# A change to a kernel

A Trainium2 kernel in raw Bass. Each change is traced through the code before it is run; then its result is given, and at the end why.

## The inputs

From the reference program:

~~~python
D_MODEL = 1024
BATCH = 1
SEQ = 256
DEPTH = 2
HEAD_DIM = 64
DIL_PAIRS = ((128, 1), (512, 4), (2048, 16))
N_DIL_GROUPS = len(DIL_PAIRS)
DIL_HEADS_PER_GROUP = 4
DIL_HEADS = N_DIL_GROUPS * DIL_HEADS_PER_GROUP
SB_HEADS = 4
DIL_WIDTH = DIL_HEADS * HEAD_DIM
SB_WIDTH = SB_HEADS * HEAD_DIM
DIL_OUT_WIDTH = DIL_HEADS_PER_GROUP * HEAD_DIM
N_BRANCHES = 2
IN_COLS = 3 * DIL_WIDTH + 3 * SB_WIDTH + N_BRANCHES * D_MODEL
D_FF = 2816
CONV_WIDTH = 3
ROPE_THETA = 500000.0
ROPE_DIM = HEAD_DIM // 4
Q_BLOCK = 128
NORM_EPS = 1e-5
MAX_POS_OFFSET = 4096
MASK_VALUE = -1e30
CHUNK = 64
N_MEM = 256
EPS = 1e-6
NEG_INF = -1e30
H_A = 8
DH_A = 64
D_LAT = 128
H_IDX = 8
DH_IDX = 64
TOPK_MAX = 256
H_B = 4
DH_B = 64
H_C = 16
H_C_KV = 2
G_C = H_C // H_C_KV
DH_C = 64
WINDOW = 128
WIN_CHUNKS = WINDOW // CHUNK
BAND = (WIN_CHUNKS + 1) * CHUNK
H_X = 4
DH_X = 64
D_FF_2 = 4 * D_MODEL
N_BUCKETS = 32
MAX_DIST = 1024
H_BIAS = H_A + H_B + H_C
N_EVEN = (DEPTH + 1) // 2
N_ODD = DEPTH // 2
def setup_inputs(seed=0):
    out = dict(first_inputs(seed))
    for name, value in second_inputs(seed + 1).items():
        if name != "x":
            out[name + "_2"] = value
    return out
def setup_inputs(seed=0):
    import zlib
    import numpy as np
    out = dict(_drawn_inputs(seed))
    spreads = {}
    factors = {'od_sinks_2': 8.0}
    for name, (base, spread) in spreads.items():
        noise = np.random.default_rng([zlib.crc32(name.encode()), seed]).standard_normal(out[name].shape)
        drawn = base * np.exp(spread * noise) if base else spread * noise
        out[name] = __import__('jax').numpy.asarray(drawn.astype(out[name].dtype))
    for name, factor in factors.items():
        out[name] = (out[name] * factor).astype(out[name].dtype)
    return out
~~~

## The kernel

This version passes the check below. Parts that the changes do not touch are left out, as marked.

~~~python
from contextlib import ExitStack
import concourse.bass as bass
import numpy as np
from concourse import mybir
F32 = mybir.dt.float32
F32R = mybir.dt.float32r
BF16 = mybir.dt.bfloat16
I32 = mybir.dt.int32
ALU = mybir.AluOpType
ACT = mybir.ActivationFunctionType
AX = mybir.AxisListType
P = 128
# ... lines 13 to 17 left out
HD = 64
# ... lines 19 to 48 left out
SCALE = HD ** -0.5
# ... lines 50 to 59 left out
C_ID, C_SBM, C_ADM, C_HOT, C_INV, C_ONE, C_TRI = 0, 128, 512, 768, 1280, 1288, 1416
# ... lines 61 to 165 left out
def build_network(nc, a, out):
    plan = Plan()
    at = 0
# ... lines 169 to 225 left out
    with ExitStack() as ctx:
# ... lines 227 to 242 left out
        work = sb("work", [P, 4608])
# ... lines 244 to 258 left out
        ps = ctx.enter_context(nc.psum_tensor("ps", [P, 8, 512], F32))
        band_dram = nc.dram_tensor("band", [NBIAS, BAND_SKEW * (PITCH + 1) + PITCH], F32, kind="Internal").ap()
        ident = cst[:, C_ID:C_ID + P]
# ... lines 262 to 269 left out
        cand = region[:, 7040:7296], work[:, 2560:2816]
        up_a, up_as, up_b = (work[:, 512 * i:512 * i + 512] for i in range(3))
        rstd_row = work[:, 1536:1536 + SEQ]
        low_part = work[:, 4096:4608]
        cv = work[:, 2048:2560]
        sl = work[:, 2560:3072]
        ut = work[:, 3072:3584]
        junk = work[:, 3072:4096]
        junk2 = qT[:, 0:8, :].rearrange("p b n -> p (b n)")
        junk_act = work[:, 0:2048].rearrange("p (i n) -> p i n", i=4)
        ystep = work[:, 2048:4096].rearrange("p (t n) -> p t n", t=TT)
        rt = work[:, 0:1536].rearrange("p (i t h d) -> p i t h d", i=4, t=TT, h=24)
        turned_in = o_nat[:].rearrange("p t (k n) -> p (t k) n", n=SEQ)
        sum_rows = work[:, 1024:1024 + 2 * P]
        band_rows = gain_b[0:NBIAS, 0:BAND_W]
        uk_nat = work[:, 0:512].rearrange("p (b n) -> p b n", b=4)
        ukT = work[:, 512:1024].rearrange("p (b n) -> p b n", b=4)
        uv = work[:, 1024:1536]
        kdup = work[:, 1536:2048]
# ... lines 289 to 355 left out
        at_x = sem("at_x")
        at_joint = sem("at_joint")
        at_ya = sem("at_ya")
        at_yd = sem("at_yd")
        at_o = sem("at_o")
# ... lines 361 to 438 left out
        def dilated_units():
            us = []
            for qt in range(TT):
                nk = P * (qt + 1)
                for h in range(HG):
                    parts, pv = [], []
                    for g in range(NG):
# ... lines 446 to 448 left out
                        pv += [proj[:, s, 1536 + i * HD:1536 + i * HD + HD] for s in range(qt + 1)]
# ... lines 450 to 474 left out
        def dsa_heads():
            hs = []
            for i in range(HA):
                b = half(i)
                hs.append((lambda qt, i=i, b=b: qT[b:b + 64, 8 + i // 2, qt * P:qt * P + P],
                           lambda nk, i=i, b=b: qT[b:b + 64, 12 + i // 2, 0:nk], causal, band_of(i),
                           lambda s, i=i: proj[:, s, HD * i:HD * i + HD], 2 * HB + i, out_beside(i), True))
            return hs
        def odd_heads():
            hs = []
            for i in range(HC):
                b, kv = half(i), i // 8
                hs.append((lambda qt, i=i, b=b: qT[b:b + 64, i // 2, qt * P:qt * P + P],
                           lambda nk, kv=kv, b=b: qT[b:b + 64, 8 + kv, 0:nk], causal, band_of(i),
                           lambda s, kv=kv: proj[:, s, 1152 + HD * kv:1152 + HD * kv + HD], i, out_columns(i), False))
            return hs
        def cross_heads():
            hs = []
            for i in range(HX):
                b = half(i)
                hs.append((lambda qt, i=i, b=b: qT[b:b + 64, i // 2, qt * P:qt * P + P],
                           lambda nk, i=i, b=b: qT[b:b + 64, 2 + i // 2, 0:nk], lambda qt: SEQ, lambda qt, nk: None,
                           lambda s, i=i: kvn[:, s, 256 + HD * i:256 + HD * i + HD], i, lambda qt, i=i: (6 + qt, P * (i // 2)), False))
            return hs
        stages = []
        for l in range(DEPTH):
            stages.append((("dil", l), dilated_units()))
        for l in range(DEPTH):
            if l % 2 == 0:
                heads = even_heads() + dsa_heads()
            else:
                heads = odd_heads()
            us = [head_unit(qt, *h) for j in range(0, len(heads), 2) for qt in range(TT) for h in heads[j:j + 2]]
            stages.append((("even" if l % 2 == 0 else "odd", l), us))
            stages.append((("cross", l), [head_unit(qt, *h) for qt in range(TT) for h in cross_heads()]))
        first_unit, n_units = {}, 0
        units_of = {}
        for k, us in stages:
            for d in us:
                d["wide"] = us[-1]["w"] > SEQ
                d["narrow"] = d["wide"] and d["w"] < 512
                d["deep"] = k[0] == "cross"
# ... lines 517 to 522 stand in the diff
            n_units += len(us)
        copied_by = []
        n_copies = {"dve": 0, "act": 0}
        for k, us in stages:
            for i, d in enumerate(us):
                if d["wide"]:
                    eng = ("dve", "act")[i % 2] if i < len(us) - 1 else "dve"
                elif k[0] == "even":
                    eng = "act" if d["joint"] or d["qt"] else "dve"
                else:
                    eng = (("dve", "dve", "dve", "act") if d["deep"] else ("act", "dve", "dve", "dve"))[i // 2 % 4]
                n_copies[eng] += d["wide"] or i % (4 if d["joint"] else 2) == 0
                copied_by.append((eng, n_copies[eng]))
        n_joint = 2 * HB * TT // 2
        low_by_pool = sorted([2 * plan.jobs["w1", l, 1][0] + h for l in range(DEPTH) for h in range(2)] +
                             [2 * plan.jobs["wo", l][0] + 1 for l in range(DEPTH)] + [2 * plan.jobs["w1", l, 0][0] for l in range(DEPTH)])
        def wait_lo(eng, m):
            if m in low_by_pool:
                eng.wait_ge(lo_pool, low_by_pool.index(m) + 1)
            else:
                eng.wait_ge(lo_done, m + 1 - sum(k < m for k in low_by_pool))
        def wait_copied(eng, u):
            by, n = copied_by[u]
            eng.wait_ge(at_yd if by == "dve" else at_ya, n)
        x_after, total = {}, 0
        for key in [k for l in range(DEPTH) for k in (("mix", l), ("ffn", l))] + [("final", 0)] + \
                [k for l in range(DEPTH) for k in (("y2", l), ("yx", l), ("ym", l))]:
            total += 2 * TT if key[0] in ("yx", "final") else 3 if key[0] in ("y2", "ym") else 2
            x_after[key] = total
        def x_count(what, l=0):
            return x_after[what, l]
        by_columns = [k for l in range(DEPTH) for k in (("pa", l), ("down", l, NFB - 1))]
        by_columns += [("w2", l, NMB - 1) for l in range(DEPTH)]
        def wait_product(eng, key, tt, c=1):
            if c == 0 and key in by_columns:
                eng.wait_ge(cols_out, TT * by_columns.index(key) + tt + 1)
            else:
                eng.wait_ge(pe_out, 4 * plan.jobs[key][-1] + 3 + tt)
        def wait_cross_out(eng, l, tt, c):
            if tt == c == 1:
                eng.wait_ge(pe_out, 4 * plan.jobs["wo", l][0] + 4)
            else:
                eng.wait_ge(wo_out, 3 * l + 2 * tt + c + 1)
        def gate_bank(c, tt):
            return ((7, 6), (5, 4), (7, 5), (7, 7))[c][tt]
        def gates_taken(l, c, tt):
            return TT * (NGC * l + c) + tt + 1
        def heads_split(i, last):
            return {4: 15, 5: 15, 6: 15, 7: last}.get(i, 10 + i)
        def wait_turned(eng, n, f=1):
            eng.wait_ge(pe_out, 4 * n + 3 + f)
# ... lines 574 to 597 left out
        def sbk(h):
            return work[:, 3072 + 384 * h:3072 + 384 * (h + 1)]
        def sba(h):
            return work[:, 1536 + 384 * h:1536 + 384 * (h + 1)]
        def sbh(h):
            return mhi[:].rearrange("p b n -> p (b n)")[:, 384 * h:384 * (h + 1)]
        def sbl(h):
            return mlo[:].rearrange("p b n -> p (b n)")[:, 384 * h:384 * (h + 1)]
        def sbz(h):
            return work[:, 384 * h:384 * (h + 1)]
        def kdup2(tt, kv):
            return kdup[:, (2 * tt + kv) * P:(2 * tt + kv + 1) * P]
        def step_of(first, u, d):
            if d["pair"] is not None:
                at = 768 * (d["pair"] % 4) + d["at"]
                return work[:, at:at + d["w"]]
            at = first + (384 * (u % 4) if d["narrow"] else 768 * (u % 2) if d["wide"] else SEQ * (u % 4))
            return work[:, at:at + d["w"]]
        def slot_free(i):
            return 0 if i < 4 else 2 if i == 4 else i - 1
        def scores_of(u, d):
            if d["narrow"]:
                return ps[:, u % 4, 0:d["w"]]
            if d["wide"]:
                return ps[:, 2 * (u % 2):2 * (u % 2) + 2, :].rearrange("p b n -> p (b n)")[:, 0:d["w"]]
            if d["deep"]:
                return ps[:, d["bank"], 0:d["w"]]
            if d["pair"] is not None:
                wide_banks = (6, 2) if d["pair"] < 5 else (7, 3) if d["pair"] < 7 else (3, 6)
                return ps[:, (wide_banks if d["qt"] else (0, 1))[u % 2], 0:d["w"]]
            if d["columns"]:
                return ps[:, ((0, 1), (7, 3))[u // 2 % 2][u % 2], 0:d["w"]]
            return ps[:, u % 2, 0:d["w"]]
        def scores_pair(d):
            return ps[:, d["bank"]:d["bank"] + 2, 0:SEQ]
        def turned(u, d):
            if d["narrow"]:
                return scores_of(u, d)
            if d["wide"]:
                return ps[:, 4:6, :].rearrange("p b n -> p (b n)")[:, 0:d["w"]]
            if d["joint"]:
# ... lines 639 to 649 stand in the diff
                at = 3072 + (384 * (u % 4) if d["narrow"] else 768 * (u % 2))
                return work[:, at:at + d["w"]]
            at = 3072 + 512 * (u // 2 % 3)
            if d["joint"]:
                at = 3072 + 3 * P * d["pair"]
# ... lines 655 to 660 stand in the diff
            return work[:, at:at + d["w"]]
        def bank_of(key):
            if key[0] == "qk2" and key[2] in (2, 3):
                return 2
            if key[0] == "qkx" and key[2] == 2:
                return 5
            if key[0] == "ox":
                return 2 + key[2]
            if key[0] == "y1" and key[2] == "b":
                return 6
            if key[0] == "o2" and key[1] % 2 and key[2] < 2:
                return (2, 0)[key[2]]
            if key[0] == "o2" and key[1] % 2 == 0 and key[2] >= 2:
                return (6, 2)[key[2] - 2]
            if key[0] == "xm":
                return ((4, 5, 0, 1), (0, 1, 2, 3))[key[2]][key[3]]
            if key[0] == "xx":
                return (4, 5, 0, 1)[key[2]]
            return 4 + plan.groups[key] % 2
        def odd_heads_at(g):
            return o_nat[:, g // 2, 512 * (g % 2):512 * (g % 2) + 512]
        def odd_spread(g):
            at = (1024, 2560)[g % 2]
            return work[:, at:at + 512]
        def dsa_heads_at(g):
            return o_nat[:, g, 0:512]
        def dsa_spread_at(g):
            return work[:, 768 * g:768 * g + 512]
        def pair_free(s):
            return 0 if s < 4 else 8 if s == 4 else 4 * (s - 1)
        def dsa_slots(g):
            return slice(2 * HB + 4 * g, 2 * HB + 4 * g + 4)
        def index_banks(key):
            _, _, qt, g = key
            t = qt * (HA // 2) + g
            return bank_of(key), (6, 7, 6, 7, 6, 7, 7, 0)[t]
# ... lines 697 to 706 left out
        def group_ready(eng, key):
            eng.wait_ge(pe_grp, plan.groups[key] + 1)
        @block.sync
        def _(sp):
            x_src = a["x"][0].rearrange("(t p) d -> p t d", p=P)
            first, second = plan.chunks[0][2], plan.chunks[1][2]
            h = HALF
            sp.dma_start(raw[:, 0, 0:512], first[:, 0:512]).then_inc(first_block_in, 16)
            sp.dma_start(turned_in[:, 1:4, :], a["x_turned"][:, 1:4, :]).then_inc(x_mid_turned_in, 16)
            sp.dma_start(raw[:, 0, 512:h], first[:, 512:h]).then_inc(first_half_in, 16)
            sp.dma_start(raw[:, 0, h:CH], first[:, h:CH]).then_inc(landed[0], 16)
# ... lines 718 to 721 left out
            for n in range(2, NCH):
# ... lines 723 to 725 left out
                if n == RAW + 2:
# ... lines 727 to 729 left out
                    sp.dma_start(work[0:NBUCKET, 3840:3840 + NBIAS], a["rel_bias_table_2"]).then_inc(rows_in, 16)
                    sp.dma_start(ident, a["cst"][:, C_ID:C_ID + P]).then_inc(ident_in, 16)
# ... lines 732 to 748 left out
        def _(pool):
# ... lines 750 to 780 left out
            def spread_shares(l):
                pool.wait_ge(share_ready, l + 1)
                nc.gpsimd.tensor_copy(spread.rearrange("p (t h d) -> p t h d", t=TT, h=HG), rden[:, :, 0:HG].unsqueeze(3).to_broadcast([P, TT, HG, HD])
# ... lines 784 to 832 left out
            for l in range(DEPTH):
# ... lines 834 to 837 left out
                if l % 2 == 0:
# ... lines 839 to 843 left out
                    def spread_shares(g):
                        pool.wait_ge(dsa_weights, 2 * (l // 2) + g + 1)
                        pool.wait_ge(at_x, first_unit["even", l] + 4 * (5 + g))
                        nc.gpsimd.tensor_copy(dsa_spread_at(g).rearrange("p (t h d) -> p t h d", t=TT, h=HG),
                                              rden[:, :, dsa_slots(g)].unsqueeze(3).to_broadcast([P, TT, HG, HD])).then_inc(dsa_spread, 1)
# ... lines 849 to 856 left out
                else:
                    n_odd = HG * (l // 2)
                    def spread_weights(g):
# ... lines 860 to 862 left out
                        nc.gpsimd.tensor_copy(odd_spread(g).rearrange("p (t h d) -> p t h d", t=TT, h=HG),
                                              rden[:, :, HG * g:HG * g + HG].unsqueeze(3).to_broadcast([P, TT, HG, HD])).then_inc(shares_spread, 1)
                    spread_weights(0)
                    spread_weights(1)
                    for g in range(2):
                        blk = slice(2 * g, 2 * g + 2)
# ... lines 869 to 872 left out
                for k, key in enumerate(("y2", "yx", "ym")):
# ... lines 874 to 878 left out
                    if key == "yx":
# ... lines 880 to 882 left out
                        for tt in range(TT):
                            pool.wait_ge(cross_weights, TT * l + tt + 1)
                            nc.gpsimd.tensor_copy(cross_spread_at(tt).rearrange("p (h d) -> p h d", h=HX),
                                                  rden[:, tt, 0:HX].unsqueeze(2).to_broadcast([P, HX, HD])).then_inc(cross_spread, 1)
# ... lines 887 to 904 left out
        def _(pe):
            def half_chunk(n, h, hi, lo, k0, outs, first, final, stream=None, at=(0, 0), middle=None):
# ... lines 907 to 914 left out
                if 0 < m < HL:
                    for tt in range(TT):
                        for k in range(kh):
                            kx, rows_ = k0 + h * kh + k, slice(tt * P, tt * P + P)
                            for c0, w, bank in outs[tt]:
                                for a_part in (hi, lo):
                                    nc.tensor.matmul(ps[:, bank, 0:w], a_part[:, kx, rows_], wh[:, k, c0:c0 + w],
                                                     start=first and h == 0 and k == 0 and a_part is hi, stop=False)
                    wait_lo(pe, m)
                    for tt in range(TT):
                        for k in range(kh):
                            kx, rows_ = k0 + h * kh + k, slice(tt * P, tt * P + P)
                            for c0, w, bank in outs[tt]:
                                mm = nc.tensor.matmul(ps[:, bank, 0:w], hi[:, kx, rows_], wl[:, k, c0:c0 + w], start=False,
# ... lines 929 to 933 left out
                for tt in range(TT):
                    rows_ = slice(tt * P, tt * P + P)
                    for k in range(kh):
                        kx = k0 + h * kh + k
                        for c0, w, bank in outs[tt]:
                            o = ps[:, bank, at[tt]:at[tt] + w]
                            nc.tensor.matmul(o, hi[:, kx, rows_], wh[:, k, c0:c0 + w], start=first and h == 0 and k == 0 and (tt == 0 or at[1] == 0),
# ... lines 941 to 943 left out
                        for c0, w, bank in outs[tt]:
                            o = ps[:, bank, at[tt]:at[tt] + w]
                            nc.tensor.matmul(o, hi[:, kx, rows_], wl[:, k, c0:c0 + w], start=False, stop=False)
                        for c0, w, bank in outs[tt]:
                            o = ps[:, bank, at[tt]:at[tt] + w]
                            mm = nc.tensor.matmul(o, lo[:, kx, rows_], wh[:, k, c0:c0 + w], start=False,
# ... lines 950 to 955 left out
            def turned_half(n, h, bank0, stream=None):
# ... lines 957 to 965 left out
                for k0 in range(0, kh, step):
                    if stream and k0:
                        stream["need"](place(2 * h + 1))
                    for f in range(2):
                        both, top = ps[:, bank0 + f, :], ps[:, bank0 + f, 0:SEQ]
                        w = slice(f * P, f * P + P)
# ... lines 972 to 1006 left out
            def spread_row(key, l):
                pe.wait_ge(rstd_ready, rs_count[key, l])
                for tt in range(TT):
                    i = NORM[key, l]
                    mm = nc.tensor.transpose(ps[:, 0, tt * P:tt * P + P], rstd[:, i, tt:tt + 1].to_broadcast([P, P]), ident)
# ... lines 1012 to 1022 left out
            def column_chunk(n, hi, lo, k0, bank, first, inside=None, last=None):
                for c in range(2):
                    for h in range(2):
# ... lines 1026 to 1029 left out
                        for tt in range(TT):
                            xh, xl = (t[:, k0 + h, tt * P:tt * P + P] for t in (hi, lo))
                            o = ps[:, bank(tt, c), :]
                            nc.tensor.matmul(o, xh, wh, start=first and h == 0, stop=False)
# ... lines 1034 to 1061 left out
            def tall_job(key, hi, lo, k0, bank, first, final, between=None, stream=None, inside=None, last=None):
                ids = plan.jobs[key]
                for j, i in enumerate(ids):
# ... lines 1065 to 1067 left out
                    if key in by_columns and i == ids[-1]:
                        column_chunk(i, hi, lo, k0 + 2 * j, bank, first and j == 0, inside, last)
                        continue
                    outs = [[(0, 512, bank(tt, 0)), (512, 512, bank(tt, 1))] for tt in range(TT)]
                    for h in range(2):
                        half_chunk(i, h, hi, lo, k0 + 2 * j, outs, first and j == 0, final and j == len(ids) - 1, stream)
# ... lines 1074 to 1085 left out
            def turn_blocks(key, srcs):
                bank = group_bank(key)
                for j, src in enumerate(srcs):
                    mm = nc.tensor.transpose(bank[:, j * P:j * P + P], src, ident)
# ... lines 1090 to 1122 left out
                return dict(turn_to=turn_to, need=need, place=gs.index, ahead=ahead)
            def x_half(n):
                return lambda h: pe.wait_ge(x_ready, n - 1 + h)
            def x_quarters(n):
                return lambda g: pe.wait_ge(x_ready, n - 2 + min(g, 2))
            def attention_steps(key):
                us, u0 = units_of[key], first_unit[key]
                wide_units = us[-1]["w"] > SEQ
                def scores(i):
                    pair = [(u0 + i + j, us[i + j]) for j in range(2)]
                    if pair[0][1]["deep"]:
                        if i == 6:
                            pe.wait_ge(at_e, u0 + 2)
                    elif pair[0][1]["columns"]:
                        pe.wait_ge(at_t, u0 + max(i - 2, 0))
                    elif pair[0][1]["narrow"]:
                        if u0:
                            pe.wait_ge(at_t, u0)
                    elif u0 + i:
                        pe.wait_ge(at_t, u0 + i)
                        if wide_units and i == 4:
                            wait_copied(pe, u0 + 2)
                            wait_copied(pe, u0 + 3)
                    for (c0, n, q, k), (c1, _, q1, k1) in zip(pair[0][1]["parts"], pair[1][1]["parts"]):
                        m0 = nc.tensor.matmul(scores_of(*pair[0])[:, c0:c0 + n], q, k, start=True, stop=pair[0][1]["sel"] is None)
                        m1 = nc.tensor.matmul(scores_of(*pair[1])[:, c1:c1 + n], q1, k1, start=True, stop=pair[1][1]["sel"] is None)
                    if pair[0][1]["sel"] is not None:
                        m0, m1 = [nc.tensor.matmul(scores_of(u, d), ident_b[:], d["sel"], start=False, stop=True) for u, d in pair]
                    m0.then_inc(at_s, 1)
                    m1.then_inc(at_s, 1)
                def turn(i):
                    u, d = u0 + i, us[i]
                    pe.wait_ge(at_e, u + 1)
                    back = 4
                    if wide_units:
                        if not d["narrow"]:
# ... lines 1159 to 1164 stand in the diff
                    mm.then_inc(at_x, 1)
                def turn_joint(i):
                    u, d = u0 + i, us[i]
                    pe.wait_ge(at_joint, n_joint * (key[1] // 2) + i // 2 + 1)
                    if i >= 8:
                        wait_copied(pe, u - 8)
                    for b in range(d["w"] // P):
                        at = b * P
                        mm = nc.tensor.transpose(turned(u, d)[:, at:at + P], step_of(1536, u, d)[:, at:at + P], ident)
                    mm.then_inc(at_x, 2)
                def values(i):
                    u, d = u0 + i, us[i]
                    wait_copied(pe, u)
                    vw = d["pv"][0].shape[-1]
                    o = ps[:, d["o_bank"], d["o_col"]:d["o_col"] + vw]
                    for b, v in enumerate(d["pv"]):
                        mm = nc.tensor.matmul(o, values_of(u, d)[:, b * P:b * P + P], v, start=b == 0, stop=b == len(d["pv"]) - 1)
                    mm.then_inc(at_o, 2 if d["joint"] else 1)
                def column_values(i):
                    pair = [(u0 + i + j, us[i + j]) for j in range(2)]
                    for u, _ in pair:
                        wait_copied(pe, u)
                    n = len(us[i]["pv"])
                    for b in range(n):
                        for u, d in pair:
                            row = half(d["slot"])
                            mm = nc.tensor.matmul(ps[row:row + HD, d["o_bank"], d["o_col"]:d["o_col"] + P], d["pv"][b],
                                                  values_of(u, d)[:, b * P:(b + 1) * P], start=b == 0, stop=b == n - 1)
                    mm.then_inc(at_o, 2)
                def turn_pair(i):
                    if us[i]["joint"]:
                        turn_joint(i)
                    else:
                        turn(i)
                        turn(i + 1)
# ... lines 1200 to 1244 left out
            def turn_bias():
# ... lines 1246 to 1248 left out
                nc.tensor.matmul(bank[0:NBIAS, :], work[0:NBUCKET, 3840:3840 + NBIAS], cst[0:NBUCKET, C_HOT:C_HOT + BAND_W],
# ... lines 1250 to 1269 left out
            for l in range(DEPTH):
# ... lines 1271 to 1341 left out
                for h in range(0, HG, 2):
                    pe.wait_ge(sb_att, HG * l + h + 2)
                    def head_out(i, q0, q1):
                        return bank[i * HD:(i + 1) * HD, SEQ * (h // 2) + q0:SEQ * (h // 2) + q1]
                    def value(i, s):
                        return proj[:, s, 2816 + (h + i) * HD:2816 + (h + i + 1) * HD]
# ... lines 1348 to 1352 left out
                def turn_shares():
# ... lines 1354 to 1356 left out
                    for b in range(2):
                        for qt in range(TT):
                            mm = nc.tensor.transpose(bank[:, SEQ * b + P * qt:SEQ * b + P * qt + P], spread[:, SEQ * qt + P * b:SEQ * qt + P * b + P], ident)
# ... lines 1360 to 1413 left out
            for l in range(DEPTH):
# ... lines 1415 to 1493 left out
                if even:
# ... lines 1495 to 1499 left out
                    def scores(s):
                        fours = [(u0 + 4 * s + j, us[4 * s + j]) for j in range(4)]
                        for qt in range(TT):
                            pair = fours[2 * qt:2 * qt + 2]
                            pe.wait_ge(at_t, u0 + 4 * s - (0 if qt or not s else 2))
                            mms = []
                            for u, d in pair:
                                (_, _, q, k), = d["parts"]
                                mms.append(nc.tensor.matmul(scores_of(u, d), q, k, start=True, stop=d["sel"] is None))
                            if pair[0][1]["joint"]:
# ... lines 1510 to 1553 left out
                else:
                    n_odd = HG * (l // 2)
                    def turn_weights(g):
# ... lines 1557 to 1559 left out
                        if g == 1:
                            pe.wait_ge(at_t, first_unit["odd", l] + len(units_of["odd", l]) - 2)
# ... lines 1562 to 1571 left out
                    scores, turn, values = attention_steps(("odd", l))
                    n = len(units_of["odd", l])
# ... lines 1574 to 1609 left out
                def query(tt, gs):
                    n = plan.jobs["wq", l][0]
                    for g in gs:
# ... lines 1613 to 1619 left out
                        rows_ = slice(tt * P, tt * P + P)
                        for k in (2 * g, 2 * g + 1):
                            nc.tensor.matmul(o, mhi[:, k, rows_], wh[:, k % 4, :], start=k == 0, stop=False)
                            m0 = nc.tensor.matmul(o, mhi[:, k, rows_], wl[:, k % 4, :], start=False, stop=False)
                            m1 = nc.tensor.matmul(o, mlo[:, k, rows_], wh[:, k % 4, :], start=False, stop=k == KD - 1)
# ... lines 1625 to 1654 left out
                def first_up():
# ... lines 1656 to 1661 left out
                    def high(step, tt, g, fs=(0, 1)):
# ... lines 1663 to 1667 left out
                        rows_ = slice(tt * P, tt * P + P)
                        for f in fs:
                            both = ps[:, step_bank(step) + f, :].rearrange("p (i n) -> p i n", i=2)[:, :, rows_]
                            for k in (2 * g, 2 * g + 1):
                                nc.tensor.matmul(both, wh[:, k % 4, f * P:f * P + P], act2[:, k, :, rows_], start=k == 0 and tt == 0, stop=False)
# ... lines 1673 to 1750 left out
        def _(act):
# ... lines 1752 to 1757 left out
            def split_half(m_last):
                while n_split[0] <= min(m_last, 2 * NCH - 1):
# ... lines 1760 to 1763 left out
                    if m == 0:
                        act.wait_ge(first_half_in, 16)
                        nc.scalar.copy(whi[:, 0, 512:w], raw[:, 0, 512:w]).then_inc(hi_done, 1)
# ... lines 1767 to 1774 left out
                    nc.scalar.copy(whi[:, m % HL, 0:w], raw[:, n % RAW, h * w:h * w + w]).then_inc(hi_done, 1)
# ... lines 1776 to 1785 left out
            def stream_hi(tag, l, hi, row=None, gs=range(4), col=None):
                for g in gs:
# ... lines 1788 to 1791 left out
                        nc.scalar.activation(hi[:, 2 * g:2 * g + 2, :], two(bank), ACT.Copy, scale=col).then_inc(grp_act, 1)
                    elif row is None:
                        nc.scalar.copy(hi[:, 2 * g:2 * g + 2, :], two(bank)).then_inc(grp_act, 1)
                    else:
                        nc.scalar.activation(hi[:, 2 * g, :], bank[:, 0:SEQ], ACT.Copy, scale=gains[:, 2 * g, row:row + 1])
                        nc.scalar.activation(hi[:, 2 * g + 1, :], bank[:, SEQ:512], ACT.Copy,
                                             scale=gains[:, 2 * g + 1, row:row + 1]).then_inc(grp_act, 1)
            def loaded_hi(g, row, signal, first=None):
                ins = nc.scalar.activation(ahi[:, 2 * g, :], turned_in[:, 2 * g, :], ACT.Copy, scale=gains[:, 2 * g, row:row + 1])
                if first:
                    ins.then_inc(first, 1)
                    act.wait_ge(x_mid_turned_in, 16)
                nc.scalar.activation(ahi[:, 2 * g + 1, :], turned_in[:, 2 * g + 1, :], ACT.Copy,
                                     scale=gains[:, 2 * g + 1, row:row + 1]).then_inc(signal, 1)
            def take(key, dst, scale=1.0, cols=512, func=ACT.Copy):
                group_ready(act, key)
                bank = ps[:, bank_of(key), 0:cols]
                nc.scalar.activation(dst, bank, func, scale=scale).then_inc(grp_act, 1)
            def blocks(t, b0, n=2):
                return t[:, b0:b0 + n, :].rearrange("p b n -> p (b n)")
            def attention(key, each=None):
                us, u0 = units_of[key], first_unit[key]
                n, wide_units = len(us), us[-1]["wide"]
                def exponents(i):
                    u, d = u0 + i, us[i]
                    act.wait_ge(at_t, u + 1)
                    if wide_units:
                        if u0 + slot_free(i):
                            act.wait_ge(at_x, u0 + slot_free(i))
                    elif key[0] == "odd":
                        act.wait_ge(at_x, u - 3)
                    s = d["slot"]
                    nc.scalar.activation(step_of(1536, u, d), step_of(0, u, d), ACT.Exp, scale=-1.0,
                                         bias=low[:, d["qt"], s:s + 1], accum_out=den[:, d["qt"], s:s + 1]).then_inc(at_e, 1)
                if key[0] == "odd":
                    for i in range(0, n + 4, 4):
                        if i < n:
                            exponents(i)
                            exponents(i + 1)
                        j = i - 4
                        if j >= 0 and copied_by[u0 + j][0] == "act":
                            act.wait_ge(at_x, u0 + j + 2)
                            act.wait_ge(at_o, u0 + j - 4)
                            nc.scalar.copy(values_of(u0 + j, us[j], True), turned_pair(u0 + j, us[j])).then_inc(at_ya, 1)
                        each(i, True)
                        if i < n:
                            exponents(i + 2)
                            exponents(i + 3)
                        each(i, False)
                    return
                if wide_units:
                    def copied(j):
                        act.wait_ge(at_x, u0 + j + 1)
                        if j >= 4:
                            act.wait_ge(at_o, u0 + j - j % 2)
                        nc.scalar.copy(values_of(u0 + j, us[j]), turned(u0 + j, us[j])).then_inc(at_ya, 1)
                    for i in range(n + WIDE_LAG):
                        each(i)
                        for j in range(4) if i == 0 else [i] if 4 <= i < n else []:
                            exponents(j)
                        for j in {3: (1, 3), 7: (5,)}.get(i, ()):
                            copied(j)
                    return
                def copied(s):
                    i = 4 * s if us[4 * s]["joint"] else 4 * s + 2
                    act.wait_ge(at_x, u0 + 4 * s + 4)
                    act.wait_ge(at_o, u0 + pair_free(s))
                    nc.scalar.copy(values_of(u0 + i, us[i], True), turned_pair(u0 + i, us[i])).then_inc(at_ya, 1)
                for s in range(n // 4 + 2):
                    if s < n // 4:
                        exponents(4 * s)
                        exponents(4 * s + 1)
                    if s >= 2:
                        copied(s - 2)
                    if s < n // 4:
                        exponents(4 * s + 2)
                        exponents(4 * s + 3)
                    each(s)
            def spread_row(key, l):
                act.wait_ge(row_out, row_at(key, l))
                nc.scalar.copy(rstd_row, ps[:, 0, 0:SEQ]).then_inc(row_ready, 1)
            def memory_hi(l, n0):
                split_half(n0 + 1)
# ... lines 1875 to 1894 left out
            for l in range(DEPTH):
# ... lines 1896 to 1910 left out
                for j in range(QKV1 // 512):
                    split_half(2 * plan.jobs["in1", l, j][-1] + 4)
                    scaled(("in1", l, j), ("x1", l), lambda tt: proj[:, tt, 512 * j:512 * j + 512], 512, [yb(0, j), yb(1, j)])
                    if l == 0 and j == 1:
                        take_bias()
                        act.wait_ge(ident_in, 16)
                        nc.scalar.copy(ident_b[:], ident).then_inc(ident_b_ready, 1)
# ... lines 1918 to 1930 left out
                for h in range(HG):
                    act.wait_ge(sb_keep, HG * l + h + 1)
                    nc.scalar.copy(sbh(h), sbk(h)).then_inc(sb_hi, 1)
# ... lines 1934 to 1946 left out
                nc.scalar.copy(blocks(mhi, 4), attended).then_inc(attended_hi, 1)
# ... lines 1948 to 1956 left out
                def low_a(b):
# ... lines 1958 to 1962 left out
                    nc.scalar.copy(two(low_part), halves_of(6)[1]).then_inc(a_low, 1)
                def low_b(b):
# ... lines 1965 to 1968 left out
                    nc.scalar.copy(two(low_part), halves_of(4)[1]).then_inc(b_low, 1)
                for b in range(NFB):
# ... lines 1971 to 1985 left out
                    nc.scalar.copy(blocks(mhi, 2 * (b % 4)), ut).then_inc(uhi, 1)
# ... lines 1987 to 2002 left out
            for l in range(DEPTH):
# ... lines 2004 to 2067 left out
                if even:
# ... lines 2069 to 2080 left out
                    def take_dsa(g):
                        act.wait_ge(diff_sum, TT * (l // 2) + g + 1)
                        act.wait_ge(at_o, first_unit["even", l] + 4 * HB + 8 * (g + 1))
                        nc.scalar.copy(dsa_heads_at(g), ps[:, (7, 3)[g], :]).then_inc(dsa_out, 1)
                    def dsa_high(g):
                        act.wait_ge(grp_dve, plan.by_number[plan.groups["o2", l, g]][2])
                        nc.scalar.copy(blocks(mhi, 2 * g), dsa_heads_at(g)).then_inc(dsa_hi, 1)
                    attention(("even", l), each=even_between)
                else:
                    n_odd = HG * (l // 2)
                    def sink_share(part):
                        heads = slice(8 * part, 8 * part + 8)
                        act.wait_ge(sink_arg, part + 1)
                        nc.scalar.activation(small[:, 12:14, heads], small[:, 14:16, heads], ACT.Exp).then_inc(sink_exp, 1)
                    def take_heads(g):
                        act.wait_ge(at_o, first_unit["odd", l] + 8 * (g + 1))
                        nc.scalar.copy(odd_heads_at(g), ps[:, (6, 2)[g % 2], :]).then_inc(heads_out, 1)
                    def heads_high(g):
                        act.wait_ge(grp_dve, plan.by_number[plan.groups["o2", l, g]][2])
                        nc.scalar.copy(blocks(mhi, 2 * g), odd_heads_at(g)).then_inc(heads_hi, 1)
# ... lines 2101 to 2124 left out
                    attention(("odd", l), each=odd_between)
# ... lines 2126 to 2167 left out
                for i, d in enumerate(us):
                    u = u0 + i
                    act.wait_ge(at_t, u + 1)
                    act.wait_ge(at_x, u - 3)
                    s = d["slot"]
                    nc.scalar.activation(step_of(1536, u, d), scores_of(u, d), ACT.Exp, scale=-1.0,
                                         bias=low[:, d["qt"], s:s + 1], accum_out=den[:, d["qt"], s:s + 1]).then_inc(at_e, 1)
                def copied(p):
                    u, d = u0 + 2 * p, us[2 * p]
                    act.wait_ge(at_x, u + 2)
                    act.wait_ge(at_o, u - 4)
                    nc.scalar.copy(values_of(u, d, True), turned_pair(u, d)).then_inc(at_ya, 1)
                def cross_hi(tt):
                    act.wait_ge(cross_scaled, TT * l + tt + 1)
                    nc.scalar.copy(cross_block(mhi, tt), by_block(cross_heads_at(tt))).then_inc(cross_high, 1)
# ... lines 2183 to 2213 left out
                for b in range(NMB):
# ... lines 2215 to 2219 left out
                    nc.scalar.copy(two(low_part), halves_of(step_bank(b))[1]).then_inc(m_low, 1)
# ... lines 2221 to 2225 left out
                    nc.scalar.copy(blocks(mhi, 2 * (b % 4)), ut).then_inc(m_hi, 1)
# ... lines 2227 to 2236 left out
        def _(dve):
# ... lines 2238 to 2273 left out
            def stream_lo(tag, l, hi, lo, row=None, gs=range(4), col=None):
                for g in gs:
# ... lines 2276 to 2278 left out
                    at = slice(2 * g, 2 * g + 2)
# ... lines 2280 to 2312 left out
            def attention(key, before=None, each=None):
                us, u0 = units_of[key], first_unit[key]
                n, wide_units = len(us), us[-1]["wide"]
                def joined(i):
# ... lines 2317 to 2322 left out
                    for j in (0, 2):
                        e0, e1 = (step_of(1536, u + j + k, us[i + j + k]) for k in range(2))
                        nc.vector.scalar_tensor_tensor(out=e0, in0=e1, scalar=rden[:, j // 2, s + 1:s + 2], in1=e0, op0=ALU.mult, op1=ALU.add).then_inc(at_joint, 1)
                def biased(i):
# ... lines 2327 to 2331 left out
                    elif key[0] == "odd":
                        dve.wait_ge(at_e, u - 3)
                    else:
                        dve.wait_ge(at_x, u0 + max(4 * (d["pair"] - 3), 0))
                    s = d["slot"]
                    nc.vector.tensor_tensor_reduce(out=step_of(0, u, d), in0=scores_of(u, d), in1=d["bias"], scale=1.0,
                                                   scalar=nsink[:, s:s + 1] if key[0] == "odd" else 3e38, op0=ALU.add, op1=ALU.min,
                                                   accum_out=low[:, d["qt"], s:s + 1]).then_inc(at_t, 1)
                if key[0] == "odd":
                    for i in range(0, n + 4, 4):
# ... lines 2342 to 2349 left out
                        for j in (i - 4, i - 2):
                            if j >= 0 and copied_by[u0 + j][0] == "dve":
                                dve.wait_ge(at_x, u0 + j + 2)
                                dve.wait_ge(at_o, u0 + j - 4)
                                nc.vector.tensor_copy(values_of(u0 + j, us[j], True), turned_pair(u0 + j, us[j])).then_inc(at_yd, 1)
                        each(i, False)
                    return
                if wide_units:
                    def copied(j):
                        dve.wait_ge(at_x, u0 + j + 1)
                        if j >= 4:
                            dve.wait_ge(at_o, u0 + j - j % 2)
                        nc.vector.tensor_copy(values_of(u0 + j, us[j]), turned(u0 + j, us[j])).then_inc(at_yd, 1)
# ... lines 2363 to 2370 left out
                def copied(s):
                    i = 4 * s
                    dve.wait_ge(at_x, u0 + i + 2)
                    dve.wait_ge(at_o, u0 + pair_free(s))
                    nc.vector.tensor_copy(values_of(u0 + i, us[i], True), turned_pair(u0 + i, us[i])).then_inc(at_yd, 1)
# ... lines 2376 to 2385 left out
            def norm_out(key, first, n, dst, ended, sums=True, outputs=True):
                us, u0 = units_of[key], first_unit[key]
                d = us[first]
                qt, s, bank, col = d["qt"], d["slot"], d["o_bank"], d["o_col"]
                r = rden[:, qt, s:s + n]
                dve.wait_ge(at_o, u0 + ended)
                if sums and key[0] == "odd":
# ... lines 2393 to 2396 left out
                if outputs:
                    nc.vector.tensor_tensor(dst, ps[:, bank, col:col + n * HD].rearrange("p (h d) -> p h d", d=HD),
                                            r.unsqueeze(2).to_broadcast([P, n, HD]), ALU.mult).then_inc(o_ready, 1)
            def heads_of(t, tt, c0, n, d=HD):
# ... lines 2401 to 2437 left out
            for l in range(DEPTH):
# ... lines 2439 to 2466 left out
                def gate_out(c, tiles=range(TT)):
                    at = slice(GC * c, GC * (c + 1))
# ... lines 2469 to 2477 left out
                for j in range(QKV1 // 512):
                    split_half(2 * plan.jobs["in1", l, j][-1] + 5)
                    if j == 2:
# ... lines 2481 to 2485 left out
                        qk = proj[:, :, 0:1536].rearrange("p t (h d) -> p t h d", d=HD)
# ... lines 2487 to 2554 left out
                dve.wait_ge(at_o, first_unit["dil", l] + len(units_of["dil", l]))
# ... lines 2556 to 2676 left out
            def finish_first_block(tiles):
                for tt in tiles:
                    for c in range(2):
                        cs = slice(512 * c, 512 * c + 512)
# ... lines 2681 to 2683 left out
            def add_normed(key, l, jobs, mid=None, banks=yb, before_second=None):
# ... lines 2685 to 2687 left out
                def gain(c, tt):
                    product(jobs[c], tt, c)
                    dve.wait_ge(ss_ready, n_sq[0] - 3 + 2 * c + tt)
                    cs = slice(512 * c, 512 * c + 512)
# ... lines 2692 to 2709 left out
                add(slice(0, 256))
                add(slice(256, 512))
                if mid:
                    mid()
                add(slice(512, D))
                dve.wait_ge(x_ready, x_count(key, l))
            def last_tiles(key, l, job):
# ... lines 2717 to 2720 left out
                def gain(tt, c):
                    product(job, tt, c)
                    dve.wait_ge(ss_ready, n_sq[0] - 3 + 2 * tt + c)
                    cs = slice(512 * c, 512 * c + 512)
# ... lines 2725 to 2738 left out
                add(0, slice(0, D)).then_inc(x_ready, 1)
# ... lines 2740 to 2744 left out
                for c in range(2):
                    add(1, slice(512 * c, 512 * c + 512)).then_inc(x_ready, 1)
                dve.wait_ge(x_ready, x_count(key, l))
            for l in range(DEPTH):
# ... lines 2749 to 2777 left out
                def latent_sums():
                    dve.wait_ge(ev_act, evs_act2(l, "in2", 2))
                    kd = kdup[:, 0:256].rearrange("p (t i d) -> p t i d", t=TT, i=2)
                    nc.vector.tensor_copy(kd, proj[:, :, 1152:1216].unsqueeze(2).to_broadcast([P, TT, 2, HD])).then_inc(kdup_ready, 1)
# ... lines 2782 to 2822 left out
                def odd_keys():
                    dve.wait_ge(ev_act, evs_act2(l, "in2", 2))
                    kd = kdup.rearrange("p (t k i d) -> p t k i d", t=TT, k=2, i=2)
                    for tt in range(TT):
                        ins = nc.vector.tensor_copy(kd[:, tt], proj[:, tt, 1024:1152].rearrange("p (k d) -> p k d", d=HD).unsqueeze(2)
                                                    .to_broadcast([P, 2, 2, HD]))
# ... lines 2829 to 2870 left out
                if even:
                    nlam = small[:, 7, 2:3]
                    n0 = 2 * plan.jobs["out2", l, 0][0]
                    def diff_out(qt):
                        dve.wait_ge(at_o, first_unit["even", l] + 4 * HB - 2 + 2 * qt)
# ... lines 2876 to 2916 left out
                else:
                    n_odd = HG * (l // 2)
                    def sink_args(part):
                        heads = slice(8 * part, 8 * part + 8)
                        dve.wait_ge(at_t, first_unit["odd", l] + 16 * (part + 1))
                        nc.vector.tensor_tensor(small[:, 14:16, heads], low[:, :, heads], nsink[:, heads].unsqueeze(1).to_broadcast([P, TT, 8]),
                                                ALU.subtract).then_inc(sink_arg, 1)
                    def weights(part):
                        heads = slice(8 * part, 8 * part + 8)
                        r = rden[:, :, heads]
                        dve.wait_ge(at_e, first_unit["odd", l] + 16 * (part + 1))
# ... lines 2928 to 2960 left out
                    attention(("odd", l), each=odd_between)
# ... lines 2962 to 2998 left out
                def copied(p):
                    u, d = u0 + 2 * p, us[2 * p]
                    dve.wait_ge(at_x, u + 2)
                    dve.wait_ge(at_o, u - 4)
                    nc.vector.tensor_copy(values_of(u, d, True), turned_pair(u, d)).then_inc(at_yd, 1)
# ... lines 3004 to 3010 left out
                def scale_heads(tt):
                    dve.wait_ge(grp_dve, plan.by_number[plan.groups["ox", l, tt]][2])
                    dve.wait_ge(at_o, u0 + HX * (tt + 1))
# ... lines 3014 to 3022 left out
                def gain(tt, c):
                    wait_cross_out(dve, l, tt, c)
                    dve.wait_ge(ss_ready, first_square + 2 * tt + c + 1)
                    cs = slice(512 * c, 512 * c + 512)
# ... lines 3027 to 3031 left out
                def add(tt, c):
                    cs = slice(512 * c, 512 * c + 512)
# ... lines 3034 to 3140 left out
~~~

## The check

Each version is built for the chip and then run in the instruction-level simulator with its race detector on. The run must end, and the outputs must be finite and agree with the reference within bounds. A version can fail by a data race, a semaphore race, a deadlock, NaN or inf, wrong values, a read of memory that it has not written, or a refusal by the build. The simulator fills memory that was never written with NaN and refuses most reads of bytes that still belong to an earlier tile.

## Change 1, to the kernel above

~~~diff
--- before.py
+++ after.py
@@ -517,6 +517,7 @@
                 d["joint"] = k[0] == "even" and d["slot"] < 2 * HB
                 d["pair"], d["at"] = (us.index(d) // 4, (0, P, 2 * P, 4 * P)[us.index(d) % 4]) if k[0] == "even" else (None, None)
                 d["columns"] = k[0] in ("odd", "cross")
+                d["halved"] = k[0] == "odd"
                 d["across"] = d["columns"] or k[0] == "even" and not d["joint"]
                 d["bank"] = (0, 2, 6, 0)[us.index(d) // 2] + us.index(d) % 2 if d["deep"] else None
             first_unit[k], units_of[k] = n_units, us
@@ -639,11 +640,20 @@
                 return ps[:, 4 + d["pair"] % 2, P * d["qt"]:P * d["qt"] + d["w"]]
             at = d["w"] * (u % 2)
             return ps[:, 4 + u // 2 % 2, at:at + d["w"]]
+        def turned_at(u, d):
+            return P * (u // 2 % 2), d["w"] // 2
+        def turned_by_rows(u, d, b, f):
+            first, w = turned_at(u, d)
+            at = first + w * (u % 2) + HD * b
+            return ps[:, 4 + f, at:at + HD]
         def pair_width(d):
             return 3 * P if d["joint"] else 2 * d["w"]
         def turned_pair(u, d):
             if d["joint"]:
                 return ps[:, 4 + d["pair"] % 2, 0:pair_width(d)]
+            if d["halved"]:
+                first, w = turned_at(u, d)
+                return ps[:, 4:6, first:first + 2 * w].rearrange("p f (b j) -> p f b j", j=HD)
             return ps[:, 4 + u // 2 % 2, 0:pair_width(d)]
         def values_of(u, d, pair=False):
             if d["wide"]:
@@ -655,6 +665,8 @@
                 return work[:, at:at + pair_width(d)] if pair else work[:, at + P * d["qt"]:at + P * d["qt"] + d["w"]]
             if d["pair"] is not None:
                 at = 3072 + 768 * (d["pair"] % 2) + SEQ * d["qt"]
+            if pair and d["halved"]:
+                return work[:, at:at + pair_width(d)].rearrange("p (b f j) -> p f b j", f=2, j=HD)
             if pair:
                 return work[:, at:at + pair_width(d)]
             at += d["w"] * (u % 2)
@@ -1159,6 +1171,16 @@
                             wait_copied(pe, u - 1)
                     elif u >= back:
                         wait_copied(pe, u - back)
+                    if d["halved"]:
+                        if i % 4 == 0:
+                            wait_copied(pe, u - 2)
+                        for b in range(d["w"] // P):
+                            for f in range(2):
+                                rows_ = slice(HD * f, HD * f + HD)
+                                mm = nc.tensor.transpose(turned_by_rows(u, d, b, f), step_of(1536, u, d)[rows_, b * P:b * P + P], ident[rows_, rows_])
+                        if i % 4 == 3:
+                            mm.then_inc(at_x, 4)
+                        return
                     for b in range(d["w"] // P):
                         at = b * P
                         mm = nc.tensor.transpose(turned(u, d)[:, at:at + P], step_of(1536, u, d)[:, at:at + P], ident)
~~~

### Trace

1. The hunks in order.
 - Hunk 1 adds `d["halved"]`, true only for the units of the odd stage.
 - Hunk 2 adds `turned_at` and `turned_by_rows` (banks 4 and 5, 64 columns a piece). It also gives `turned_pair` a form that spans `ps[:, 4:6, ...]`.
 - Hunk 3 gives `values_of(..., True)` a four-dimensional view of the same `work` bytes.
 - Hunk 4 changes the PE `turn`: two half-height transposes per block, an added `wait_copied(pe, u - 2)` at `i % 4 == 0`, and `at_x` raised by 4 only at `i % 4 == 3`.

2. Unit numbers. The two dilated stages hold 2 tiles x 4 heads = 8 units each, so 16. The even stage has 8 joint and 8 DSA heads on two tiles, so 32. The first cross stage has 8. The odd stage starts at 16 + 32 + 8 = 56, a multiple of 4, and has 32 units. So `u % 4` equals `i % 4`. Each group of four is two units with w = 128, then two with w = 256 (taking `causal` as P*(qt+1), its definition being left out).

3. Placement in PSUM. For i = 0, 1: first = 0, w = 64, columns 0:64 and 64:128. For i = 2: first = 128, w = 128, b = 0 and 1 give 128:192 and 192:256. For i = 3: 256:320 and 320:384. Half f goes to bank 4 + f. Nothing overlaps inside a group, and 384 columns fit in 512. The next group, i = 4..7, uses the same columns.

4. Does the copy put the halves back in order? The source is `[P, 2, nb, 64]` with nb = 2 or 4. The destination view `(b f j) -> p f b j` places block b, half f, query j at 128*b + 64*f + j. For i = 3, b = 1 the source block is 3, so the destination begins at 384, equal to `w * (u % 2) + P * b` = 256 + 128. `column_values` reads exactly that, so the values are right.

5. Transpose operands. Input rows 0:64 or 64:128 with `ident[rows_, rows_]` start on the same partition. The output is `[128, 64]` fp32 starting at partition 0. The two row tiles write different banks, 4 and 5, which honours the Trainium skill's PSUM page: different row tiles may not write one bank at the same time. The operands are legal on the printed lines.

6. Can PE overwrite data not yet copied? At i = 4, `wait_copied(pe, u - back)` covers pair (0, 1) and the new line covers pair (2, 3), so both banks are drained. At i = 5, 6 and 7 the u - 4 waits name pairs already covered. At i = 28 the waits name units 24 and 26. At i = 0 they name cross units, and `u - 2` is cross unit 6, copied by `act`. Writes after reads are ordered.

7. Can a copy read while PE still writes? Units 0 to 2 leave `at_x` alone and unit 3 adds 4. The TensorE page says matmuls complete in program order, so a count of u0 + 4 covers all transposes of the group. ACT's `act.wait_ge(at_x, u - 3)` for unit 4 now passes only after unit 3 is turned, which is later than needed and safe. The total over 32 units is still 32.

8. Does the coarser count close a cycle? Turning 2 and 3 needs `at_e` for units 2 and 3. ACT issues those exponents in its trip i = 0, before `exponents(4)` waits. Turning 4 now needs DVE's copy of pair 2, which comes after earlier DVE work in trip 4. `biased(7)` waits for `at_e` only at u - 3, that is exponent 3. PE must issue `scores(6)` before `turn(4)`, and `turn(2)` before `column_values(0)`. The PE loop (lines 1574 to 1609) is left out, so this order stays unproved; no printed line shows a cycle.

9. Who reads banks 4 and 5 within a group? For a stage that is not deep, `copied_by` uses `("act", "dve", "dve", "dve")[i // 2 % 4]`.
 - Pair 0 goes to ACT, pairs 2, 4 and 6 to DVE, pair 8 to ACT, pair 10 to DVE.
 - Before the change pair 0 lay in bank 4 and pair 2 in bank 5, so the two engines never met.
 - After it, ACT's copy of pair 0 reads `ps[:, 4:6, 0:128]` and DVE's copy of pair 2 reads `ps[:, 4:6, 128:384]`. Both cover all partitions of both banks.

10. Does anything order those two copies?
 - ACT in trip 4: `exponents(4)`, `exponents(5)`, then `act.wait_ge(at_x, u0 + j + 2)` = 58, `act.wait_ge(at_o, u0 + j - 4)` = 52, then the copy with `at_ya`.
 - DVE in trip 4: `at_x` at least 60 and `at_o` at least 54, then the copy with `at_yd`. Values for this stage cannot be needed, because 54 is below u0 = 56.
 - `at_x` jumps from 56 to 60 in one increment, so both `at_x` waits open together.
 - Neither engine's printed copy path waits for the other's `at_ya` or `at_yd`. The DVE waits on `at_e` before it reach only earlier exponents: `biased(7)` needs exponent 3, while ACT copies after exponent 5.
 - PE orders both copies before `turn(4)`, but not against each other.

11. Could hidden lines order them? Lines 2342 to 2349 and the `each` callbacks are left out. The printed requirements of the two copies contain no such edge. The same pairing recurs in groups 8, 16 and 24, with `at_o` floors of 60 and 62 in group 8, and no edge between the engines there either.

12. Is read beside read harmless? The PSUM page says it is not: ScalarE reading and VectorE reading one bank and quadrant at once raises `PSUM_COLLISION`, disjoint columns included, and colliding readers mostly get wrong data. Its rule is to guard by bank and quadrant, not by address. The disjoint columns 0:128 and 128:384 therefore do not close the suspicion. Elsewhere the kernel keeps such readers apart: even and cross pairs alternate banks by `u // 2 % 2`, the wide turns wait for `copied(u - 1)`, and the `gain` functions wait on `ss_ready` before taking a product.

13. Weighing. Layout, operands, counts and PE write-after-read all close. A deadlock is possible through the unseen PE order. The fault the printed lines do show is the unordered pair of ACT and DVE copies over the same banks 4 and 5, met in the first group of the odd stage (units 56 to 59). It is a PSUM bank conflict, which the check counts as a data race. The forecast is that the race detector stops this version there.

Verdict before the run: it fails with a data race (chance of passing: 17 in 100).

### Result

The version failed with a data race.

~~~text
PsumBankConflict: PSUM bank conflict (core 0): Activation READ(ps) and the earlier DVE READ(ps) both use PSUM bank 4, partitions 0-31, and nothing orders them: the earlier instruction is DVE instruction #1202 and engine Activation is only synchronized with DVE instructions through #1197.
Prior Instruction I-14401 : DVE TensorCopy wait:S[at_o]>=54 out=[dt.float32@work_set+4096:[[4608, 128], [64, 2], [128, 4], [1, 64]]] in=[dt.float32@ps_set+2176:[[4096, 128], [512, 2], [1, 256]]]  update:S[at_yd]++1
Current Instruction I-11544 : ACT TensorCopy wait:S[at_o]>=52 out=[dt.float32@work_set+3584:[[4608, 128], [64, 2], [128, 2], [1, 64]]] in=[dt.float32@ps_set+2048:[[4096, 128], [512, 2], [1, 128]]]  update:S[at_ya]++1
~~~

## Trying a fix

Step 10 found it: DVE's copy of pair 2 (`at_o` 54, columns from 128) and ACT's of pair 0 (`at_o` 52) share bank 4 unordered. DVE must wait for the ACT copy; `wait_copied` on its group's first pair supplies that.

~~~diff
--- before.py
+++ after.py
@@ -2374,4 +2374,6 @@
                                 dve.wait_ge(at_x, u0 + j + 2)
                                 dve.wait_ge(at_o, u0 + j - 4)
+                                if j % 4 == 2:
+                                    wait_copied(dve, u0 + j - 2)
                                 nc.vector.tensor_copy(values_of(u0 + j, us[j], True), turned_pair(u0 + j, us[j])).then_inc(at_yd, 1)
                         each(i, False)
~~~

DVE's second copy now follows ACT's first in groups 0, 8, 16 and 24; the other groups wait on DVE's own earlier copy. The next group is ordered through PE's waits. ACT copies after exponents i and i + 1, whose `biased` steps likely precede DVE's copies, so no cycle is expected. Left-out PE order and callbacks, or a later user of banks 4 and 5, could still hide a fault; a pass is likelier than not. Chance of passing: 77 in 100.

The patched version passed the check.

The run confirms that one DVE wait on ACT's copy suffices in the simulator; the patched version was not run on a chip. It cures the fault: in the groups that mix ACT and DVE the two copies can no longer run at once. The half transposes stay. In the groups copied by DVE alone the wait is on DVE's own earlier copy and is not needed. The try's "must" is too strong: an ACT wait on DVE's copy would also order the two reads, and one engine for both pairs of a group would also cure the fault, since the rule is about two engines.

## Why change 1 failed

The rule comes from the Trainium skill's PSUM page: two engines may not touch one PSUM bank and quadrant unordered, reads included. In the original kernel `4 + u // 2 % 2` gave a group's two pairs a bank each, which kept these copies apart. A chip could be harmed wherever the two copies overlap in time: the page measures ScalarE and VectorE reads of disjoint columns colliding, with wrong data.

The trace in hindsight. The forecast was right; steps 9 and 10 decided it.

Step 12 is false where it says "even and cross pairs alternate banks by `u // 2 % 2`". Joint even units use `4 + d["pair"] % 2`; the expression holds for cross and the other even units. Step 9 is too wide where it gives the tuple for any stage that is not deep: wide units and the even stage take branches of their own before it. For the odd stage, whose pairs the step lists, the tuple holds.

Step 8 left the PE order open, and step 11 left open lines between the engines. The message settles that no hidden line orders the first group's two copies. The patched version keeps the four-unit `at_x` increment and the half transposes, so in the simulator it has no deadlock and the layout of steps 3 to 5 gives right values.

To carry over. When a PSUM view is widened over more banks, list which engines read or write each bank it now covers, and look for an order between different engines per bank and quadrant, even between reads of disjoint columns.
